# A change to a kernel

A Trainium2 kernel in raw Bass. Each change is traced through the code before it is run; then its result is given, and at the end why.

## The inputs

From the reference program:

~~~python
D_MODEL = 1024
BATCH = 1
SEQ = 256
DEPTH = 1
DEC_BATCH = 1
DEC_SEQ = 1024
PAST_LEN = 128
H_RET = 4
DK_RET = 128
DV_RET = 128
RET_CHUNK = 128
H_HG = 4
DK_HG = 128
DV_HG = 128
HG_CHUNK = 64
N_EXPERTS = 16
CAPACITY_FACTOR = 2
D_EXPERT = 2048
ROPE_BASE = 10000.0
NORM_EPS = 1e-6
RET_QK = H_RET * DK_RET
RET_V = H_RET * DV_RET
HG_K = H_HG * DK_HG
HG_V = H_HG * DV_HG
COL_SIZES = [RET_QK, RET_QK, RET_V, RET_V, HG_K, HG_V, HG_K, HG_K, HG_V, D_MODEL, D_MODEL]
D_IN = int(sum(COL_SIZES))
kernel_name = "hybrid_bidir_retention_hgrn2_ec_moe"
_drawn_inputs = setup_inputs
def setup_inputs(seed: int = 0) -> dict:
    key = jax.random.key(seed)
    ks = jax.random.split(key, 24)
    nrm = lambda k, shape, scale: jax.random.normal(k, shape, jnp.float32) * scale
    gain = lambda k, shape: 1.0 + 0.01 * jax.random.normal(k, shape, jnp.float32)
    L, D = DEPTH, D_MODEL
    return {
        "x_prompt": nrm(ks[0], (BATCH, SEQ, D), 1.0),
        "x_sample": nrm(ks[1], (DEC_BATCH, DEC_SEQ, D), 1.0),
        "c_prompt": nrm(ks[2], (BATCH, D), 1.0),
        "c_sample": nrm(ks[3], (DEC_BATCH, D), 1.0),
        "w_ada": nrm(ks[4], (L, D, 6 * D), 0.5 * D ** -0.5),
        "b_ada": nrm(ks[5], (L, 6 * D), 0.01),
        "g_pre1": gain(ks[6], (L, D)),
        "g_post1": gain(ks[7], (L, D)),
        "w_in": nrm(ks[8], (L, D, D_IN), D ** -0.5),
        "gn_ret": gain(ks[9], (L, RET_V)),
        "gn_hg": gain(ks[10], (L, HG_V)),
        "lb_logits": nrm(ks[11], (L + 1, HG_K), 0.5),
        "w_br_ret": nrm(ks[12], (L, RET_V, D), RET_V ** -0.5),
        "w_br_hg": nrm(ks[13], (L, HG_V, D), HG_V ** -0.5),
        "w_out": nrm(ks[14], (L, D, D), D ** -0.5),
        "g_pre2": gain(ks[15], (L, D)),
        "g_post2": gain(ks[16], (L, D)),
        "w_router": nrm(ks[17], (L, D, N_EXPERTS), D ** -0.5),
        "w_gate": nrm(ks[18], (L, N_EXPERTS, D, D_EXPERT), D ** -0.5),
        "w_up": nrm(ks[19], (L, N_EXPERTS, D, D_EXPERT), D ** -0.5),
        "w_down": nrm(ks[20], (L, N_EXPERTS, D_EXPERT, D), D_EXPERT ** -0.5),
    }
def setup_inputs(seed=0):
    import zlib
    import numpy as np
    out = dict(_drawn_inputs(seed))
    spreads = {}
    factors = {'g_pre1': 2.843,
     'g_post1': 3.163,
     'gn_ret': 6.272,
     'gn_hg': 5.029,
     'g_pre2': 2.682,
     'g_post2': 8.0}
    for name, (base, spread) in spreads.items():
        noise = np.random.default_rng([zlib.crc32(name.encode()), seed]).standard_normal(out[name].shape)
        drawn = base * np.exp(spread * noise) if base else spread * noise
        out[name] = __import__('jax').numpy.asarray(drawn.astype(out[name].dtype))
    for name, factor in factors.items():
        out[name] = (out[name] * factor).astype(out[name].dtype)
    return out
~~~

## The kernel

This version passes the check below. Parts that the changes do not touch are left out, as marked.

~~~python
from contextlib import ExitStack
import numpy as np
import concourse.bass as bass
from concourse import mybir
F32 = mybir.dt.float32
F32R = mybir.dt.float32r
U32 = mybir.dt.uint32
U8 = mybir.dt.uint8
ALU = mybir.AluOpType
ACT = mybir.ActivationFunctionType
AX_X = mybir.AxisListType.X
P = 128
D = 1024
KC = D // P
SEQS = (256, 1024)
NTOK = sum(SEQS)
NT = NTOK // P
# ... lines 18 to 27 left out
NE = 16
# ... lines 29 to 31 left out
BLKS = [(0, 512), (512, 512), (1024, 256)]
# ... lines 33 to 37 left out
def shape_constants():
# ... lines 39 to 55 left out
    masks = []
# ... lines 57 to 77 left out
def phase_modulation(nc, t):
    with ExitStack() as ctx:
        sb = lambda n, s, d=F32: ctx.enter_context(nc.sbuf_tensor(n, s, d))
        sems = []
        def sem(n):
            sems.append(ctx.enter_context(nc.semaphore("m_" + n)))
            return sems[-1]
        PER = 4
        PARTS = 3
        NJ = PARTS * PER
        QW = D // 4
        NW = 4
        NX = NT // 2
        COLS1 = 2 * PER
        x_sb = sb("x_sb", [P, NT, D])
# ... lines 93 to 97 left out
        bias = sb("bias", [P, PARTS, QW])
        mod = sb("mod", [P, PARTS, QW])
        post = sb("post", [P, QW])
        pre_cols = sb("pre_cols", [P, KC])
        lb_cols = sb("lb_cols", [P, 2, HEADS])
# ... lines 103 to 110 stand in the diff
        s_x = [sem(f"x{i}") for i in range(NX)]
        s_csilu, s_mod, s_modsb, s_col = sem("csilu"), sem("mod"), sem("modsb"), sem("col")
        s_cols, s_ss, s_var, s_rstd, s_xn = sem("cols"), sem("ss"), sem("var"), sem("rstd"), sem("xn")
# ... lines 114 to 120 stand in the diff
        def evacuate(eng, u):
            tl, hf = divmod(u, 2)
            g = TILE_GROUP[tl]
            eng.wait_ge(s_xt, u + 1)
            for c in range(4):
                cc = 4 * hf + c
                dst, src = t.hT[:, cc, tl * P:(tl + 1) * P], ps_x[u % 4][:, c * P:(c + 1) * P]
# ... lines 128 to 133 left out
        def tile_of(x, tl):
            return x[:, :, tl * P:(tl + 1) * P]
        blocks = ctx.enter_context(ExitStack())
        block = blocks.enter_context(nc.Block())
        @block.sync
        def _(sp):
            def load_w(j):
                if j >= NW:
                    sp.wait_ge(s_mod, j - NW + 1)
                sp.dma_start(w_ring[:, j % NW], w_ada[j // PER, j % PER]).then_inc(s_w[j % NW], 16)
# ... lines 144 to 153 stand in the diff
                o = 2 * i - FIRST_TILE[g]
                sp.dma_start(x_sb[:, 2 * i:2 * i + 2], rows[:, o:o + 2]).then_inc(s_x[i], 16)
# ... lines 156 to 183 stand in the diff
        def _(pe):
            def mod_rows(j):
                pe.wait_ge(s_w[j % NW], 16 * (j // NW + 1))
                v, i = divmod(j, PER)
                if i == 0 and v >= 2:
                    pe.wait_ge(s_modsb, v - 1)
                mm = ada_rows(pe, ps_mod[v % 2], c_pad, w_ring[:, j % NW], i)
                mm.then_inc(s_mod, 1)
            def columns():
                for v in range(2):
                    for h in range(2):
                        o = (2 * v + h) * P
                        mm = pe.transpose(ps_col[:, o:o + P], mod[:, v, h * P:(h + 1) * P], t.ident[:])
# ... lines 197 to 203 stand in the diff
                    cc = 4 * hf + c
                    mm = pe.transpose(ps_x[u % 4][:, c * P:(c + 1) * P], x_sb[:, tl, cc * P:(cc + 1) * P], t.ident[:])
                mm.then_inc(s_xt, 1)
            pe.wait_ge(s_csilu, 1)
            for j in range(COLS1):
                mod_rows(j)
# ... lines 210 to 220 stand in the diff
                act.dma_start(t.ident[:], t.c_ident).then_inc(s_small, 16)
                act.dma_start(pre_cols[:], t.g_pre1[0].rearrange("(c p) -> p c", p=P)).then_inc(s_small, 16)
# ... lines 223 to 227 left out
                for r in range(2):
                    act.dma_start(bias[r:P:32], t.b_ada[0][0:PARTS * D].rearrange("(v g x) -> g v x", g=4, x=QW)).then_inc(s_bias, 16)
                    act.dma_start(post[r:P:32], t.g_post1[0].rearrange("(g x) -> g x", x=QW)).then_inc(s_small, 16)
# ... lines 231 to 235 left out
            def squares(i):
                act.wait_ge(s_x[i], 16)
                for tl in (2 * i, 2 * i + 1):
                    act.drain()
                    act.activation(square[:, 0:D], x_sb[:, tl], ACT.Square,
                                   accum_out=ssum[:, tl:tl + 1]).then_inc(s_ss, 1)
            def root(i):
                act.wait_ge(s_var, i + 1)
                act.activation(ssum[:, 2 * i:2 * i + 2], ssum[:, 2 * i:2 * i + 2], ACT.Sqrt).then_inc(s_rstd, 1)
            def high(tl):
                act.wait_ge(s_xact, tl + 1)
                act.wait_ge(s_xdve, tl + 1)
# ... lines 248 to 270 stand in the diff
            pool.memset(c_pad[:], 0.0)
            pool.memset(bias[:], 0.0)
            pool.memset(post[:], 0.0)
            pool.drain()
            pool.sem_inc(s_zero, 1)
            for tl in range(1, NT, 2):
# ... lines 277 to 284 stand in the diff
                dve.wait_ge(s_lb, 2)
                dve.tensor_copy(t.head_cols[:, :, 0], lb_low[:])
# ... lines 287 to 289 left out
            def rows(v):
                dve.wait_ge(s_mod, PER * (v + 1))
                dve.tensor_tensor(mod[:, v], ps_mod[v % 2][:, 0:QW], bias[:, v], ALU.add).then_inc(s_modsb, 1)
            def scale_shift(scale, shift):
                dve.wait_ge(s_col, 1)
                for r in range(2):
                    sh, sc = (ps_col[:, 2 * P * x:2 * P * (x + 1)].rearrange("p (h g r) -> p g h r", h=2, g=4)[:, :, :, r]
# ... lines 297 to 302 left out
                dve.sem_inc(s_cols, 1)
            def gate_row(v):
                dve.drain()
                dve.tensor_tensor(post[:], mod[:, v], post[:], ALU.mult).then_inc(s_rows, 1)
            def norm(i):
                v = ssum[:, 2 * i:2 * i + 2]
                dve.wait_ge(s_ss, 2 * i + 2)
                dve.tensor_scalar(v, v, 1.0 / D, EPS, ALU.mult, ALU.add)
                dve.drain()
                dve.reciprocal(v, v).then_inc(s_var, 1)
# ... lines 313 to 353 stand in the diff
        psum = lambda n: ctx.enter_context(nc.psum_tensor(n, [P, 512], F32))
        t.head_sems = []
        def sem(n):
            t.head_sems.append(ctx.enter_context(nc.semaphore("h_" + n)))
            return t.head_sems[-1]
        rot, masks, leaves, ones = t.rot, t.masks, t.leaves, t.ones
        w_raw, w_low, w_high = t.w_raw, t.w_low, t.w_high
        h_high, h_low = t.h_high, t.h_low
# ... lines 362 to 386 left out
        rqdT = key_dec[:].rearrange("p d t x -> p d (t x)")
        tmp = rk_dec[:].rearrange("p d t x -> p (d t x)")[:, 0:512]
# ... lines 389 to 395 stand in the diff
        s_w = [sem(f"w{i}") for i in range(3)]
        s_high, s_low = sem("high"), sem("low")
        s_a, s_aact, s_adve = sem("a"), sem("aact"), sem("adve")
# ... lines 399 to 404 left out
        s_rec, s_sqrt, s_norm, s_out = sem("rec"), sem("sqrt"), sem("norm"), sem("out")
# ... lines 406 to 409 left out
        units = [(k, b) for k in ("ff", "fb", "q", "ih", "vr") for b in range(3)]
# ... lines 411 to 478 left out
        def bank_a(u):
            return ps_a[u % NA]
# ... lines 481 to 484 left out
        block = ctx.enter_context(nc.Block())
        @block.sync
        def _(sp):
            def load(n, k):
                before = former(n, k)
                if before is not None:
                    sp.wait_ge(s_a, unit_of(before[0], *last_unit[groups[before[1]]]) + 1)
                src = w_in[column_group[k], n] if n < HEADS else t.w_zv[first_gates[k][1]][first_gates[k][0]]
                sp.dma_start(w_raw[:, slot_of[k]], src).then_inc(s_w[slot_of[k]], 16)
# ... lines 494 to 499 stand in the diff
                sp.dma_start(ret_c[:], t.c_ret[n]).then_inc(s_in, 16)
# ... lines 501 to 506 left out
                for k in ("ff", "q", "fb"):
# ... lines 508 to 515 left out
        def _(pe):
            def project(n, kind, b):
                u = unit_of(n, kind, b)
                bank = bank_a(u)
                if u >= NA:
                    evacuated(pe, u - NA)
# ... lines 522 to 537 left out
                mm.then_inc(s_a, 1)
# ... lines 539 to 615 left out
            def outputs(n, mixer, pr, values, qd, st):
                for g in range(3):
# ... lines 618 to 620 left out
                    for x in range(m):
# ... lines 622 to 628 left out
                        for k, (lhs, rhs) in enumerate(ops):
                            mm = pe.matmul(bank_s(n, su)[:, x * P:(x + 1) * P], lhs, rhs,
# ... lines 631 to 643 stand in the diff
                    project(n, "q", b)
                project(n, "ih", 0)
# ... lines 646 to 648 left out
                project(n, "ih", 1)
                turn_values(n, "ih", 0)
                scores(n, 2)
                project(n, "ih", 2)
                turn_values(n, "ih", 1)
                project(n, "vr", 0)
                turn_values(n, "ih", 2)
                scores(n, 3)
                project(n, "vr", 1)
                turn_values(n, "vr", 0)
                scores(n, 4)
                project(n, "vr", 2)
                turn_values(n, "vr", 1)
                project(n, "qk", 0)
                turn_values(n, "vr", 2)
                scores(n, 5)
                project(n, "qk", 1)
# ... lines 666 to 703 left out
        def _(act):
            def high(n, k):
# ... lines 706 to 708 left out
                act.activation(w_high[:, s], w_raw[:, s], ACT.Copy).then_inc(s_high, 1)
            def forget(n, d, b):
                u = unit_of(n, "fb" if d else "ff", b)
                o, m = BLKS[b]
                act.wait_ge(s_a, u + 1)
# ... lines 714 to 721 left out
            def keep_values(n, kind, b):
                u = unit_of(n, kind, b)
                o, m = BLKS[b]
                act.wait_ge(s_a, u + 1)
# ... lines 726 to 738 left out
            def gate(n, kind, b):
                u = unit_of(n, kind, b)
                o, m = BLKS[b]
                act.wait_ge(s_a, u + 1)
# ... lines 743 to 792 left out
            def root(n, mixer):
                act.wait_ge(s_rec, 2 * n + mixer + 1)
                act.activation(rstd[:, mixer], rstd[:, mixer], ACT.Sqrt).then_inc(s_sqrt, 1)
            act.sem_inc(s_high, 1)
# ... lines 797 to 866 left out
            for b, (o, m) in enumerate(BLKS):
                u = unit_of(HEADS, "ff", b)
                act.wait_ge(s_a, u + 1)
# ... lines 870 to 872 left out
        def _(pool):
            for n in range(HEADS):
                for tl in range(NT):
                    x, p = tl % 2, tl // 2
                    pool.wait_ge(s_rm, n * NT + tl + 1)
                    if p >= 1:
                        pool.wait_ge(s_kd, 2 * (n * NT + tl - 1))
                        pool.wait_ge(s_t, turned(n, "qk", p - 1) + 1)
                    mc, ms = (m12[:, k].rearrange("p (a h x) -> p a h x", a=2, h=2) for k in range(2))
                    o = qk[:, x].rearrange("p a (h x) -> p a h x", h=2)
                    pool.tensor_tensor(o[:, :, 0], mc[:, :, 0], ms[:, :, 1], ALU.subtract)
                    pool.tensor_tensor(o[:, :, 1], ms[:, :, 0], mc[:, :, 1], ALU.add).then_inc(s_rot, 1)
        @block.vector
        def _(dve):
# ... lines 887 to 906 left out
            def keep_queries(n, b):
                u = unit_of(n, "q", b)
                o, m = BLKS[b]
                dve.wait_ge(s_a, u + 1)
# ... lines 911 to 913 left out
            def sub(n, i):
# ... lines 915 to 941 left out
                dve.sem_inc(s_sub, 1)
            def mul(n, i):
# ... lines 944 to 962 left out
                dve.sem_inc(s_mul, 1)
# ... lines 964 to 981 left out
            def spread(n):
# ... lines 983 to 985 left out
                dve.sem_inc(s_prob, 1)
            def rotate(n, p, x):
                u = unit_of(n, "qk", p)
                tl = 2 * p + x
                dve.wait_ge(s_a, u + 1)
# ... lines 991 to 1000 left out
                dve.sem_inc(s_rm, 1)
            def chain(n, su0, st, decay, between={}):
                for k in range(4):
# ... lines 1004 to 1016 left out
                    dve.sem_inc(s_sfree, 1)
                    if k in between:
                        rotate(n, *between[k])
                dve.sem_inc(s_state, 1)
# ... lines 1021 to 1026 left out
            def ret_probs(n):
# ... lines 1028 to 1034 left out
                dve.sem_inc(s_prob, 1)
# ... lines 1036 to 1065 left out
            def gate_outputs(n, mixer):
# ... lines 1067 to 1076 left out
                dve.sem_inc(s_out, 1)
            dve.sem_inc(s_low, 1)
            for k in ("fb", "q"):
                low(0, k)
                dve.sem_inc(s_low, 1)
            for n in range(HEADS):
                if n >= 1:
                    gate_outputs(n - 1, 0)
                    low(n, "fb")
                    dve.sem_inc(s_low, 1)
                    gate_outputs(n - 1, 1)
                    low(n, "q")
                    dve.sem_inc(s_low, 1)
# ... lines 1090 to 1092 left out
                dve.sem_inc(s_low, 1)
# ... lines 1094 to 1106 left out
                dve.sem_inc(s_low, 2)
# ... lines 1108 to 1115 left out
                dve.sem_inc(s_low, 1)
# ... lines 1117 to 1134 left out
                dve.sem_inc(s_low, 1)
# ... lines 1136 to 1141 left out
                dve.sem_inc(s_low, 1)
# ... lines 1143 to 1146 left out
                dve.sem_inc(s_low, 1)
# ... lines 1148 to 1154 left out
def split_products(pe, out, w_high, w_low, x_high, x_low, start, stop):
    pe.matmul(out, w_high, x_high, start=start, stop=False)
    pe.matmul(out, w_high, x_low, start=False, stop=False)
    return pe.matmul(out, w_low, x_high, start=False, stop=stop)
# ... lines 1159 to 1161 left out
def phase_branch_gates(nc, t):
    with ExitStack() as ctx:
        sb = lambda n, s, d=F32: ctx.enter_context(nc.sbuf_tensor(n, s, d))
        sem = lambda n: ctx.enter_context(nc.semaphore("z_" + n))
        w_raw, w_low, w_high = t.w_raw, t.w_low, t.w_high
# ... lines 1167 to 1174 left out
        QW = D // 4
# ... lines 1176 to 1179 left out
        ps_mod, ps_col = (ctx.enter_context(nc.psum_tensor(n, [P, 512], F32)) for n in ("ps_zm", "ps_zc"))
        s_wa = [sem(f"wa{i}") for i in range(2)]
        s_zero, s_pad, s_vec, s_ada, s_rows, s_col = (sem(n) for n in ("zero", "pad", "vec", "ada", "rows", "col"))
        w_ada = t.w_ada[0].rearrange("(p k) (v n) -> v k p n", k=KC, v=6)
        block = ctx.enter_context(nc.Block())
        @block.sync
        def _(sp):
            def load_a(j):
                if j >= 2:
                    sp.wait_ge(s_ada, j - 1)
                sp.dma_start(w_a[:, j % 2], w_ada[3 + j // KC, j % KC]).then_inc(s_wa[j % 2], 16)
# ... lines 1191 to 1202 left out
            for r in range(2):
                sp.dma_start(bias[r:P:32], t.b_ada[0][3 * D:5 * D].rearrange("(v g x) -> g v x", g=4, x=QW)).then_inc(s_vec, 16)
            with nc.allow_non_contiguous_dma(reason="a vector into columns, once"):
                sp.dma_start(pre_cols[:], t.g_pre2[0].rearrange("(c p) -> p c", p=P)).then_inc(s_vec, 16)
            load_a(0)
            load_a(1)
            for s in t.head_sems:
                sp.sem_clear(s)
# ... lines 1211 to 1220 stand in the diff
        @block.gpsimd
        def _(pool):
            pool.memset(c_pad[:], 0.0)
            pool.memset(bias[:], 0.0)
            pool.drain()
            pool.sem_inc(s_zero, 1)
        @block.tensor
        def _(pe):
            def ada(j):
                pe.wait_ge(s_wa[j % 2], 16 * (j // 2 + 1))
                if j == KC:
                    pe.wait_ge(s_rows, 1)
                k = j % KC
                for g in range(4):
                    mm = pe.matmul(ps_mod[32 * g:32 * g + 32, 0:QW], c_pad[:, k], w_a[:, j % 2, g * QW:(g + 1) * QW],
                                   start=(k == 0), stop=(k == KC - 1), tile_position=(0, 32 * g))
                mm.then_inc(s_ada, 1)
            def columns():
                pe.wait_ge(s_rows, 2)
                for v in range(2):
                    for h in range(2):
                        o = (2 * v + h) * P
                        mm = pe.transpose(ps_col[:, o:o + P], mod[:, v, h * P:(h + 1) * P], t.ident[:])
                mm.then_inc(s_col, 1)
            for k in range(1, NG):
# ... lines 1246 to 1248 left out
                for b, (o, m) in enumerate(BLKS):
                    u = 3 * (k - 1) + b
                    if u >= NB:
                        pe.wait_ge(s_sig, u - NB + 1)
                    for c in range(KC):
# ... lines 1254 to 1264 stand in the diff
            def high(k):
                s = SLOT[k % 3]
                if k >= 3:
                    act.wait_ge(s_w[k % 3], 16 * ((k - 3) // 3 + 1))
                act.activation(w_high[:, s], w_raw[:, s], ACT.Copy).then_inc(s_high, 1)
# ... lines 1270 to 1272 left out
            for k in range(1, NG):
                for b, (o, m) in enumerate(BLKS):
# ... lines 1275 to 1282 left out
        def _(dve):
            def rows(v):
                dve.wait_ge(s_ada, KC * (v + 1))
                dve.tensor_tensor(mod[:, v], ps_mod[:, 0:QW], bias[:, v], ALU.add).then_inc(s_rows, 1)
            def scale_shift():
                dve.wait_ge(s_col, 1)
                for r in range(2):
                    sh, sc = (ps_col[:, 2 * P * x:2 * P * (x + 1)].rearrange("p (h g r) -> p g h r", h=2, g=4)[:, :, :, r]
# ... lines 1291 to 1294 left out
                                             op0=ALU.add, op1=ALU.mult)
            for k in range(2, NG):
# ... lines 1297 to 1309 stand in the diff
        sb = lambda n, s, d=F32: ctx.enter_context(nc.sbuf_tensor(n, s, d))
        sem = lambda n: ctx.enter_context(nc.semaphore("g_" + n))
# ... lines 1312 to 1316 left out
        ps = [[ctx.enter_context(nc.psum_tensor(f"ps_g{i}{k}", [P, 512], F32)) for k in range(2)] for i in range(2)]
# ... lines 1318 to 1320 left out
        block = ctx.enter_context(nc.Block())
        @block.sync
        def _(sp):
            def load_sig(u):
                o, m = BLKS[u % 3]
# ... lines 1326 to 1333 left out
            sp.dma_start(t.gate1[:], t.gates_dram[0].unsqueeze(0).to_broadcast([P, 2, D])).then_inc(t.s_next, 16)
# ... lines 1335 to 1342 left out
        def _(pe):
            for u in range(NU):
                n, b = divmod(u, 3)
                o, m = BLKS[b]
                if u >= 2:
                    pe.wait_ge(s_free, u - 1)
                if b == 0:
                    pe.wait_ge(s_blow, n + 1)
                for z in range(2):
                    if n == 0:
                        pe.wait_ge(s_ylow, 2 * b + z + 1)
                    for c in range(HEADS):
                        mm = split_products(pe, ps[u % 2][z][:, 0:m], t.w_br_high[:, n % 2, z, c], t.w_br_low[:, n % 2, z, c],
                                            t.yT_high[:, 1 - z, c, o:o + m], t.yT_low[:, 1 - z, c, o:o + m],
                                            c == 0, c == HEADS - 1)
                mm.then_inc(s_mm, 1)
        @block.scalar
        def _(act):
            def rows_high(b, z):
                o, m = BLKS[b]
                act.activation(t.yT_high[:, 1 - z, :, o:o + m], t.yT[:, 1 - z, :, o:o + m], ACT.Copy).then_inc(s_yhigh, 1)
            def branch_high(o):
                if o % 2 == 0:
                    act.wait_ge(t.s_branch, 64 + 32 * (o // 2))
                else:
                    act.wait_ge(t.s_branch1, 32 * (o // 2 + 1))
                act.activation(t.w_br_high[:, o % 2], t.w_br[:, o % 2], ACT.Copy).then_inc(s_bhigh, 1)
            branch_high(0)
            for b in range(3):
                for z in range(2):
                    rows_high(b, z)
            for o in range(1, KC):
                branch_high(o)
        @block.vector
        def _(dve):
            def rows_low(b, z):
                o, m = BLKS[b]
                dve.wait_ge(s_yhigh, 2 * b + z + 1)
                dve.tensor_tensor(t.yT_low[:, 1 - z, :, o:o + m], t.yT[:, 1 - z, :, o:o + m], t.yT_high[:, 1 - z, :, o:o + m],
                                  ALU.subtract).then_inc(s_ylow, 1)
            def branch_low(o):
                dve.wait_ge(s_bhigh, o + 1)
                dve.tensor_tensor(t.w_br_low[:, o % 2], t.w_br[:, o % 2], t.w_br_high[:, o % 2], ALU.subtract).then_inc(s_blow, 1)
            def parts(u):
# ... lines 1387 to 1395 left out
                dve.sem_inc(s_part, 1)
# ... lines 1397 to 1410 left out
        def _(pool):
            for u in range(NU):
                o, m = BLKS[u % 3]
                pool.wait_ge(s_part, u + 1)
                pool.tensor_tensor(t.mergedT[:, u // 3, o:o + m], part[:, u % 2, 0, 0:m],
                                   part[:, u % 2, 1, 0:m], ALU.add).then_inc(s_add, 1)
def phase_residual(nc, t):
    with ExitStack() as ctx:
        sb = lambda n, s, d=F32: ctx.enter_context(nc.sbuf_tensor(n, s, d))
        sem = lambda n: ctx.enter_context(nc.semaphore("r_" + n))
        psum = lambda n: ctx.enter_context(nc.psum_tensor(n, [P, 512], F32))
# ... lines 1422 to 1442 left out
        def rows(tl):
            g = TILE_GROUP[tl]
            o = (tl - FIRST_TILE[g]) * P
            return xs[g][o:o + P]
        block = ctx.enter_context(nc.Block())
        @block.sync
        def _(sp):
            for tl in range(2):
                sp.dma_start(x[:, tl], rows(tl)).then_inc(s_x[tl], 16)
# ... lines 1452 to 1454 left out
            for tl in range(NT):
                if 2 <= tl + 2 < NT:
                    if tl >= 1:
                        sp.wait_ge(s["x1"], tl)
                    sp.dma_start(x[:, (tl + 2) % 3], rows(tl + 2)).then_inc(s_x[(tl + 2) % 3], 16)
# ... lines 1460 to 1471 left out
        def _(pool):
            pool.memset(zero[:], 0.0).then_inc(s["zero"], 1)
            for tl in range(NT):
                pool.wait_ge(s["scaled"], tl + 1)
                pool.wait_ge(s_x[tl % 3], 16 * (tl // 3 + 1))
                pool.tensor_tensor(x1[:, tl % 3], x1[:, tl % 3], x[:, tl % 3], ALU.add).then_inc(s["x1"], 1)
# ... lines 1478 to 1528 left out
        def _(act):
            def squares(tl):
                act.wait_ge(s["o"], tl + 1)
                for hf in range(2):
                    ins = act.activation(junk[:, hf * 512:(hf + 1) * 512], ps_o[tl % 2][hf][:], ACT.Square,
                                         accum_out=ss[:, 0, tl, hf:hf + 1])
                ins.then_inc(s["ss"], 1)
                act.wait_ge(s["var"], tl + 1)
                act.activation(std[:, 0, tl:tl + 1], var[:, 0, tl:tl + 1], ACT.Sqrt).then_inc(s["std"], 1)
            def norm(tl):
                act.wait_ge(s["x1"], tl + 1)
                act.drain()
                act.activation(junk[:], x1[:, tl % 3], ACT.Square, accum_out=ss[:, 1, tl, 0:1]).then_inc(s["ss2"], 1)
                act.wait_ge(s["var2"], tl + 1)
                act.activation(std[:, 1, tl:tl + 1], var[:, 1, tl:tl + 1], ACT.Sqrt)
                act.drain()
                if tl >= 2:
                    act.wait_ge(s_nd[tl % 2], 16 * (tl // 2))
                    act.wait_ge(s["t"], 2 * (tl - 1))
                act.activation(normed[:, tl % 2], x1[:, tl % 3], ACT.Identity, scale=std[:, 1, tl:tl + 1]).then_inc(s["n"], 1)
# ... lines 1549 to 1579 left out
        def _(dve):
            def split(tl):
# ... lines 1582 to 1588 left out
                dve.tensor_tensor(m_low[:, tl % 2], raw, cut[:, tl % 2], ALU.subtract).then_inc(s["mlow"], 1)
# ... lines 1590 to 1598 left out
            def scaled(tl):
# ... lines 1600 to 1610 left out
                dve.sem_inc(s["scaled"], 1)
# ... lines 1612 to 1625 left out
            for c in range(KC):
                dve.wait_ge(s["wohigh"], c + 1)
                dve.tensor_tensor(t.w_out_low[:, c], t.w_out_raw[:, c], t.w_out_high[:, c], ALU.subtract).then_inc(s["wolow"], 1)
# ... lines 1629 to 1667 left out
SPLIT = 4
# ... lines 1669 to 1679 left out
def phase_choice(nc, t):
    with ExitStack() as ctx:
        sb = lambda n, s, d=F32: ctx.enter_context(nc.sbuf_tensor(n, s, d))
        sem = lambda n: ctx.enter_context(nc.semaphore("c_" + n))
        CS, CP = CAPS[1], CAPS[0]
# ... lines 1685 to 1695 left out
        first = sb("first", [P, NE])
# ... lines 1697 to 1700 left out
        PER, QW = 4, D // 4
        w_a = sb("w_ada_c", [P, PER, 2, D])
        c_pad = sb("c_pad_c", [P, KC, 32])
        bias, post, row = (sb(n, [P, QW]) for n in ("bias_c", "post_c", "row_c"))
        s_wa = [sem(f"wa{i}") for i in range(PER)]
        s_zero, s_pad, s_rows, s_m, s_mc, s_gate, s_gstore = (sem(n) for n in ("zero", "pad", "rows", "m", "mc", "gate", "gstore"))
        w_ada = t.w_ada[0][:, 5 * D:6 * D].rearrange("(p i k) n -> i p k n", i=PER, k=2)
        s_a, s_flip, s_f, s_t, s_cols, s_b = (sem(n) for n in ("a", "flip", "f", "t", "cols", "b"))
        block = ctx.enter_context(nc.Block())
# ... lines 1710 to 1732 left out
        def _(act):
            act.wait_ge(s_zero, 1)
            act.activation(c_pad[:, :, 0:2], t.c_silu[:], ACT.Copy).then_inc(s_pad, 1)
            act.wait_ge(s_m, 1)
            act.activation(row[:], ps_m[:, 0:QW], ACT.Copy).then_inc(s_mc, 1)
        @block.gpsimd
        def _(pool):
            pool.memset(c_pad[:], 0.0)
            pool.memset(bias[:], 0.0)
            pool.memset(post[:], 0.0)
            pool.drain()
            pool.sem_inc(s_zero, 1)
            pool.wait_ge(s_rows, 64)
            pool.wait_ge(s_mc, 1)
            pool.tensor_tensor(row[:], row[:], bias[:], ALU.add)
            pool.drain()
            pool.tensor_tensor(row[:], row[:], post[:], ALU.mult).then_inc(s_gate, 1)
# ... lines 1750 to 1808 left out
def phase_experts(nc, t):
    CS, CP = CAPS[1], CAPS[0]
    with ExitStack() as ctx:
        sb = lambda n, s, d=F32: ctx.enter_context(nc.sbuf_tensor(n, s, d))
        sem = lambda n: ctx.enter_context(nc.semaphore("e_" + n))
        psum = lambda n: ctx.enter_context(nc.psum_tensor(n, [P, 512], F32))
        w_high, w_low = (sb(n, [P, SPLIT, 2048], F32R) for n in ("we_high", "we_low"))
# ... lines 1816 to 1818 left out
        xp = sb("xp", [P, 2, KC, CP])
# ... lines 1820 to 1827 left out
        ps_h, ps_x = psum("ps_eh"), psum("ps_ex")
# ... lines 1829 to 1832 left out
        s_rows, s_xt, s_xev, s_xh, s_xl = sem("rows"), sem("xt"), sem("xev"), sem("xh"), sem("xl")
        s_oact, s_odve, s_oprompt = sem("oact"), sem("odve"), sem("oprompt")
        s_add, s_stored, s_last = sem("add"), sem("stored"), sem("last")
# ... lines 1836 to 1841 left out
        block = ctx.enter_context(nc.Block())
        @block.sync
        def _(sp):
            sp.dma_start(t.gate2[:], t.gates_dram[1].unsqueeze(0).to_broadcast([P, 2, D])).then_inc(s_last, 16)
            for s in range(RAW, NPW):
                kind, b, i = PIECES_W[s - RAW]
                sp.wait_ge(s_low, s - RAW + 1)
                sp.wait_ge(s_pg if kind == "gu" else s_pd, b + 1)
                load_piece(sp, t, s)
            sp.wait_ge(s_pg, NBLK)
            sp.dma_start(t.x1_sb, t.x1_dram.rearrange("(t p) d -> p t d", p=P)).then_inc(s_last, 16)
            sp.wait_ge(s_last, 32)
# ... lines 1854 to 1885 left out
        def _(pe):
            def turn_x(e, r):
                n = 3 * e + r
                if r == 0:
                    pe.wait_ge(s_rows, 32 * (e + 1))
# ... lines 1891 to 1987 left out
        def _(act):
            def high(s):
# ... lines 1990 to 1992 left out
                act.activation(w_high[:, s % SPLIT], t.ring[:, s % RAW], ACT.Copy).then_inc(s_high, 1)
# ... lines 1994 to 2035 left out
        def _(dve):
            def low(s):
                dve.wait_ge(s_high, s + 1)
                dve.tensor_tensor(w_low[:, s % SPLIT], t.ring[:, s % RAW], w_high[:, s % SPLIT], ALU.subtract).then_inc(s_low, 1)
            def hidden_low(b):
# ... lines 2041 to 2043 left out
                dve.tensor_tensor(hT_low[:], ps_h[:].rearrange("p (k n) -> p k n", k=4), hT_high[:], ALU.subtract).then_inc(s_htl, 1)
# ... lines 2045 to 2056 left out
            def x_low(e, r):
                if r < 2:
                    dve.wait_ge(s_xh, 2 * e + r + 1)
                    dve.tensor_tensor(xs_low[:, e % 2, 4 * r:4 * r + 4], xs[:], xs_high[:, e % 2, 4 * r:4 * r + 4],
                                      ALU.subtract).then_inc(s_xl, 1)
# ... lines 2062 to 2099 left out
def phase_output(nc, t):
    with ExitStack() as ctx:
        sb = lambda n, s, d=F32: ctx.enter_context(nc.sbuf_tensor(n, s, d))
        sem = lambda n: ctx.enter_context(nc.semaphore("o_" + n))
# ... lines 2104 to 2110 left out
        block = ctx.enter_context(nc.Block())
        @block.sync
        def _(sp):
            for k in range(NT // 2):
                sl = slice(2 * k, 2 * k + 2)
                sp.dma_start(moe[:, sl], t.moe_dram.rearrange("(t p) d -> p t d", p=P)[:, sl]).then_inc(t.s_ring[k], 16)
            for tl in range(NT):
                g = TILE_GROUP[tl]
                o = (tl - FIRST_TILE[g]) * P
                sp.wait_ge(s_y, tl + 1)
                sp.dma_start(outs[g][o:o + P], x1[:, tl]).then_inc(s_st, 16)
            sp.wait_ge(s_st, 16 * NT)
        @block.scalar
        def _(act):
            def root(tl):
                act.wait_ge(s_var, tl + 1)
                act.activation(ss[:, tl:tl + 1], ss[:, tl:tl + 1], ACT.Sqrt).then_inc(s_std, 1)
            for tl in range(NT):
                act.wait_ge(t.s_ring[tl // 2], pieces[tl // 2] + 16)
                act.drain()
                act.activation(junk[:], moe[:, tl], ACT.Square, accum_out=ss[:, tl:tl + 1]).then_inc(s_ss, 1)
                if tl >= 1:
                    root(tl - 1)
            root(NT - 1)
# ... lines 2135 to 2157 left out
def build_program(nc, ins, outs):
# ... lines 2159 to 2168 left out
    t.gates_dram = scratch("gates_dram", (2, 2, D))
# ... lines 2170 to 2177 left out
    with ExitStack() as ctx:
# ... lines 2179 to 2184 left out
        with ExitStack() as mix:
            with ExitStack() as later:
                t.mergedT = later.enter_context(nc.sbuf_tensor("mergedT", [P, KC, NTOK], F32))
                with nc.sbuf_tensor("w_out_raw", [P, KC, D], F32) as t.w_out_raw:
# ... lines 2189 to 2191 left out
            t.h_high = mix.enter_context(nc.sbuf_tensor("h_high", [P, KC, NTOK], F32R))
            with nc.sbuf_tensor("hT", [P, KC, NTOK], F32) as t.hT:
                pass
            t.h_low = mix.enter_context(nc.sbuf_tensor("h_low", [P, KC, NTOK], F32R))
            with ExitStack() as later:
                t.w_br_high = later.enter_context(nc.sbuf_tensor("w_br_high", [P, 2, 2, HEADS, P], F32R))
                t.part = later.enter_context(nc.sbuf_tensor("part", [P, 2, 2, 512], F32))
            with ExitStack() as later:
                t.cut = later.enter_context(nc.sbuf_tensor("cut_m", [P, 2, KC, P], F32))
                t.m_high, t.m_low = (later.enter_context(nc.sbuf_tensor(n, [P, 2, KC, P], F32R)) for n in ("m_high", "m_low"))
            with nc.sbuf_tensor("w_raw", [P, 3, KC, P], F32) as t.w_raw:
                pass
            t.w_low = mix.enter_context(nc.sbuf_tensor("w_low", [P, 3, KC, P], F32R))
            t.w_high = mix.enter_context(nc.sbuf_tensor("w_high", [P, 3, KC, P], F32R))
            ZA = NCOLG * HEADS * P
            t.w_zv = t.w_in[0][:, ZA:ZA + 2 * D].rearrange("(c p) (z o x) -> z o p c x", p=P, z=2, o=KC)
            with ExitStack() as heads:
                hsb = lambda n, s, d=F32: heads.enter_context(nc.sbuf_tensor(n, s, d))
                with nc.sbuf_tensor("square", [P, D], F32) as t.square:
                    pass
                t.rot = hsb("rot", [P, SEQS[1] // P, 2, 64])
# ... lines 2213 to 2220 stand in the diff
            t.w_r = mix.enter_context(nc.sbuf_tensor("w_r", [P, KC, NE], F32))
            t.s_branch = mix.enter_context(nc.semaphore("branch"))
            t.s_branch1 = mix.enter_context(nc.semaphore("branch1"))
            t.s_next = mix.enter_context(nc.semaphore("next"))
            with ExitStack() as branch:
                with nc.sbuf_tensor("w_br", [P, 2, 2, HEADS, P], F32) as t.w_br:
# ... lines 2227 to 2261 left out
~~~

## The check

Each version is built for the chip and then run in the instruction-level simulator with its race detector on. The run must end, and the outputs must be finite and agree with the reference within bounds. A version can fail by a data race, a semaphore race, a deadlock, NaN or inf, wrong values, a read of memory that it has not written, or a refusal by the build. The simulator fills memory that was never written with NaN and refuses most reads of bytes that still belong to an earlier tile. The race detector takes semaphore waits and drains, with what follows from them, as order. Queue order serves between TensorE's matmuls and transposes, except in the row-tile case below; on another engine it does not order a compute instruction's write after an earlier compute instruction's read, whatever the distance. It also counts as data races, when nothing orders them, two engines on one PSUM bank and 32-partition quadrant, reads included; two matmuls from different row tiles of one tiling mode into one bank and quadrant; and two Pool instructions in which different Q7 cores both read or both write the same 16 partitions, the cores being counted from each operand's start partition. A wait on an engine's compute instruction covers its earlier compute instructions. Most reads of SBUF or PSUM bytes last written under another tensor's name are refused, padding included.

## Change 1, to the kernel above

~~~diff
--- before.py
+++ after.py
@@ -103,8 +103,7 @@
         lb_diff = sb("lb_diff", [P, HEADS])
         lb_low = sb("lb_low", [P, HEADS])
         gn_cols = sb("gn_cols", [P, 2, HEADS])
-        ps_mod = [ctx.enter_context(nc.psum_tensor(f"ps_mod{i}", [P, 512], F32)) for i in range(2)]
-        ps_col = ctx.enter_context(nc.psum_tensor("ps_col", [P, 512], F32))
+        ps_mod0 = ctx.enter_context(nc.psum_tensor("ps_mod0", [P, 512], F32))
         ps_x = [ctx.enter_context(nc.psum_tensor(f"ps_x{i}", [P, 512], F32)) for i in range(4)]
         s_c, s_bias, s_small, s_masks = sem("c"), sem("bias"), sem("small"), sem("masks")
         s_w = [sem(f"w{i}") for i in range(NW)]
@@ -114,7 +113,8 @@
         s_xt, s_xact, s_xdve = sem("xt"), sem("xact"), sem("xdve")
         s_hh, s_zero = sem("hh"), sem("zero")
         s_rows, s_lb, s_gstore, s_head = sem("rows"), sem("lb"), sem("gstore"), sem("head")
-        s_whigh, s_first = sem("whigh"), sem("first")
+        s_whigh, s_first, s_xp, s_hl = sem("whigh"), sem("first"), sem("xp"), sem("hl")
+        ps_mod, ps_col = [ps_mod0, ps_x[2]], ps_x[3]
         NSMALL = 8
         w_ada = t.w_ada[0].rearrange("(p i k) (v n) -> v i p k n", i=PER, k=2, v=6)
         w_in = t.w_in[0][:, 0:NCOLG * HEADS * P].rearrange("(c p) (g h x) -> g h p c x", p=P, g=NCOLG, h=HEADS)
@@ -144,10 +144,6 @@
             with nc.allow_non_contiguous_dma(reason="vectors into columns, once"):
                 for g, c in enumerate((t.c_prompt, t.c_sample)):
                     sp.dma_start(c_raw[:, :, g], c[0].rearrange("(p k) -> p k", k=KC)).then_inc(s_c, 16)
-                load_w(0)
-                load_w(1)
-                load_w(2)
-                load_w(3)
             def load_x(i):
                 g = TILE_GROUP[2 * i]
                 rows = (t.x_prompt, t.x_sample)[g][0].rearrange("(t p) d -> p t d", p=P)
@@ -156,28 +152,27 @@
             def load_head(k):
                 sp.dma_start(t.w_raw[:, k], w_in[(FF, FB, QH)[k], 0]).then_inc(s_head if k else s_first, 16)
             load_x(0)
-            load_w(4)
-            load_w(5)
+            load_w(0)
             load_x(1)
+            load_w(1)
+            load_x(2)
+            load_w(2)
+            load_x(3)
+            load_w(3)
+            load_x(4)
             load_head(0)
-            load_w(6)
-            load_w(7)
-            for i in range(2, NX):
-                load_x(i)
-            load_w(8)
+            for j in range(4, NJ):
+                load_w(j)
             load_head(1)
-            load_w(9)
             load_head(2)
-            load_w(10)
-            load_w(11)
-            sp.wait_ge(s_rows, 1)
-            for r in range(2):
-                sp.dma_start(t.gates_dram[0][r].rearrange("(g x) -> g x", x=QW), post[r:P:32]).then_inc(s_gstore, 16)
             sp.dma_start(t.leaves[:], t.c_leaves).then_inc(s_head, 16)
             sp.wait_ge(s_ss, NT)
             sp.dma_start(t.rot[:], t.c_rot).then_inc(s_head, 16)
             sp.wait_ge(s_xt, 2)
             sp.dma_start(x_sb[:, 0, 0:3 * 32].rearrange("p (m x) -> p m x", x=32), t.c_masks).then_inc(s_masks, 16)
+            sp.wait_ge(s_rows, 1)
+            for r in range(2):
+                sp.dma_start(t.gates_dram[0][r].rearrange("(g x) -> g x", x=QW), post[r:P:32]).then_inc(s_gstore, 16)
             sp.wait_ge(s_gstore, 32)
             sp.wait_ge(s_head, 16 * (2 + 2))
         @block.tensor
@@ -197,7 +192,9 @@
                 mm.then_inc(s_col, 1)
             def turn(u):
                 tl, hf = divmod(u, 2)
-                pe.wait_ge(s_xn, tl + 1)
+                pe.wait_ge(s_xp if tl % 2 else s_xn, tl // 2 + 1)
+                if u == 3:
+                    pe.wait_ge(s_cols, 1)
                 if u >= 4:
                     pe.wait_ge(s_xact if u % 2 == 0 else s_xdve, (u - 4) // 2 + 1)
                 for c in range(4):
@@ -210,11 +207,21 @@
             pe.wait_ge(s_small, 16 * NSMALL)
             pe.wait_ge(s_modsb, 2)
             columns()
+            def project(b):
+                o, m = BLKS[b]
+                pe.wait_ge(s_hl, (o + m) // P)
+                for c in range(KC):
+                    split_products(pe, t.ps_a[b][:, 0:m], t.w_high[:, 0, c], t.w_low[:, 0, c],
+                                   t.h_high[:, c, o:o + m], t.h_low[:, c, o:o + m], c == 0, c == KC - 1)
             for tl in range(NT):
                 turn(2 * tl)
                 turn(2 * tl + 1)
-                if tl >= NT - PER:
-                    mod_rows(COLS1 + tl - (NT - PER))
+                if 2 <= tl < 2 + PER:
+                    mod_rows(COLS1 + tl - 2)
+                if tl == 6:
+                    project(0)
+            project(1)
+            project(2)
         @block.scalar
         def _(act):
             with nc.allow_non_contiguous_dma(reason="vectors into columns, once"):
@@ -248,23 +255,18 @@
                 act.activation(tile_of(t.h_high, tl), tile_of(t.hT, tl), ACT.Copy).then_inc(s_hh, 1)
             act.wait_ge(s_lb, 1)
             act.activation(lb_low[:], lb_diff[:], ACT.Sigmoid).then_inc(s_lb, 1)
-            squares(0)
-            root(0)
+            for i in range(NX):
+                squares(i)
+                if i >= 1:
+                    root(i - 1)
+            root(NX - 1)
             act.wait_ge(s_first, 16)
             act.activation(t.w_high[:, 0], t.w_raw[:, 0], ACT.Copy).then_inc(s_whigh, 1)
-            squares(1)
-            root(1)
             act.wait_ge(s_cols, 1)
             for tl in range(NT):
                 evacuate(act, 2 * tl)
                 if tl >= 1:
                     high(tl - 1)
-                i = tl // 2 + 2
-                if i < NX:
-                    if tl % 2 == 0:
-                        squares(i)
-                    else:
-                        root(i)
             high(NT - 1)
         @block.gpsimd
         def _(pool):
@@ -277,8 +279,7 @@
                 pool.wait_ge(s_rstd, tl // 2 + 1)
                 pool.tensor_scalar(x_sb[:, tl], x_sb[:, tl], ssum[:, tl:tl + 1], None, ALU.mult)
                 pool.drain()
-                pool.wait_ge(s_xn, tl)
-                pool.sem_inc(s_xn, 1)
+                pool.sem_inc(s_xp, 1)
         @block.vector
         def _(dve):
             def head_columns():
@@ -313,41 +314,35 @@
                 dve.wait_ge(s_rstd, i + 1)
                 dve.tensor_scalar(x_sb[:, 2 * i], x_sb[:, 2 * i], ssum[:, 2 * i:2 * i + 1], None, ALU.mult)
                 dve.drain()
-                if i >= 1:
-                    dve.wait_ge(s_xn, 2 * i)
                 dve.sem_inc(s_xn, 1)
             dve.memset(t.ones[:], 1.0)
             dve.wait_ge(s_bias, 32)
             def low(tl):
                 dve.wait_ge(s_hh, tl + 1)
-                dve.tensor_tensor(tile_of(t.h_low, tl), tile_of(t.hT, tl), tile_of(t.h_high, tl), ALU.subtract)
+                dve.tensor_tensor(tile_of(t.h_low, tl), tile_of(t.hT, tl), tile_of(t.h_high, tl), ALU.subtract).then_inc(s_hl, 1)
             dve.wait_ge(s_small, 16 * NSMALL)
             dve.tensor_sub(lb_diff[:], lb_cols[:, 0], lb_cols[:, 1]).then_inc(s_lb, 1)
-            rows(0)
             head_columns()
-            norm(0)
+            for i in range(NX):
+                norm(i)
             dve.wait_ge(s_whigh, 1)
             dve.tensor_tensor(t.w_low[:, 0], t.w_raw[:, 0], t.w_high[:, 0], ALU.subtract)
-            norm(1)
+            dve.drain()
+            rows(0)
             rows(1)
             scale_shift(t.scale1[:], t.shift1[:])
             for tl in range(NT):
                 evacuate(dve, 2 * tl + 1)
                 if tl >= 1:
                     low(tl - 1)
-                if tl % 2 == 1 and tl // 2 + 2 < NX:
-                    norm(tl // 2 + 2)
-            rows(2)
-            gate_row(2)
+                if tl == 8:
+                    rows(2)
+                    gate_row(2)
+                    dve.wait_ge(s_masks, 16)
+                    dve.tensor_copy(t.masks[:], x_sb[:, 0, 0:3 * 32].rearrange("p (m x) -> p m x", x=32))
             low(NT - 1)
-            dve.wait_ge(s_masks, 16)
-            dve.tensor_copy(t.masks[:], x_sb[:, 0, 0:3 * 32].rearrange("p (m x) -> p m x", x=32))
         blocks.close()
-        with nc.Block() as block:
-            @block.sync
-            def _(sp):
-                for s in sems:
-                    sp.sem_clear(s)
+        t.first_sems = sems
 def phase_heads(nc, t):
     with ExitStack() as ctx:
         sb = lambda n, s, d=F32: ctx.enter_context(nc.sbuf_tensor(n, s, d))
@@ -389,7 +384,7 @@
         vT = {"ih": rqkT[:, 0], "vr": rqkT[:, 1]}
         ysb = rqkT[:].rearrange("p m (t x) -> p m t x", x=P)
         NA, NS = 3, 3
-        ps_a = [psum(f"ps_a{i}") for i in range(NA)]
+        ps_a = t.ps_a
         ps_s = [psum(f"ps_s{i}") for i in range(NS)]
         ps_t = [psum(f"ps_t{i}") for i in range(2)]
         s_in, s_store = sem("in"), sem("store")
@@ -494,6 +489,8 @@
             def store(n, m):
                 sp.wait_ge(s_out, 2 * n + m + 1)
                 sp.dma_start(t.yT_dram[m, n], gated_of[n % 2][:, 1 - m]).then_inc(s_store, 16)
+            for s in t.first_sems:
+                sp.sem_clear(s)
             for n in range(HEADS):
                 if n >= 1:
                     sp.wait_ge(s_state, 2 * n)
@@ -631,13 +628,14 @@
                                            start=(k == 0), stop=(k == len(ops) - 1))
                     mm.then_inc(s_y, 1)
             for n in range(HEADS):
-                project(n, "ff", 0)
                 if n >= 1:
+                    project(n, "ff", 0)
                     turn_outputs(n - 1, 0)
-                project(n, "ff", 1)
-                if n >= 1:
+                    project(n, "ff", 1)
                     turn_outputs(n - 1, 1)
-                project(n, "ff", 2)
+                    project(n, "ff", 2)
+                else:
+                    pe.sem_inc(s_a, 3)
                 for b in range(3):
                     project(n, "fb", b)
                 for b in range(3):
@@ -1211,10 +1209,9 @@
             for k in range(1, NG):
                 if k + 3 < NG:
                     load(k + 3)
-                if k <= KC:
-                    for j in (2 * k, 2 * k + 1):
-                        if j < 2 * KC:
-                            load_a(j)
+                if 3 <= k < 3 + KC - 1:
+                    load_a(2 * k - 4)
+                    load_a(2 * k - 3)
                 store(k)
             for i in range(3):
                 sp.wait_ge(s_store[i], 16 * len([k for k in range(1, NG) if k % 3 == i]))
@@ -1254,11 +1251,11 @@
                         mm = split_products(pe, ps[u % NB][:, 0:m], w_high[:, s, c], w_low[:, s, c],
                                             t.h_high[:, c, o:o + m], t.h_low[:, c, o:o + m], c == 0, c == KC - 1)
                     mm.then_inc(s_mm, 1)
-                    if k == 1 and b == 0:
+                    if k == 3 and b == 0:
                         pe.wait_ge(s_pad, 1)
-                    if k <= KC and b != 1:
-                        ada(2 * (k - 1) + b // 2)
-                    if k == KC + 2 and b == 0:
+                    if 3 <= k < 3 + KC and b != 1:
+                        ada(2 * (k - 3) + b // 2)
+                    if k == KC + 4 and b == 0:
                         columns()
         @block.scalar
         def _(act):
@@ -1297,13 +1294,12 @@
                 s = SLOT[k % 3]
                 dve.wait_ge(s_high, k - 1)
                 dve.tensor_tensor(w_low[:, s], w_raw[:, s], w_high[:, s], ALU.subtract).then_inc(s_low, 1)
-                if k == 2:
+                if k == KC // 2 + 4:
                     dve.wait_ge(s_vec, 48)
-                if k == KC // 2 + 2:
                     rows(0)
-                if k == KC + 2:
+                if k == KC + 4:
                     rows(1)
-                if k == KC + 4:
+                if k == KC + 6:
                     scale_shift()
 def phase_merge(nc, t):
     with ExitStack() as ctx:
@@ -2213,8 +2209,10 @@
                 t.masks = hsb("masks", [P, 3, 32], U8)
                 t.leaves = hsb("leaves", [P, 2, 32])
                 t.ones = hsb("ones", [P, P])
-                phase_modulation(nc, t)
-                phase_heads(nc, t)
+                with ExitStack() as banks:
+                    t.ps_a = [banks.enter_context(nc.psum_tensor(f"ps_a{i}", [P, 512], F32)) for i in range(3)]
+                    phase_modulation(nc, t)
+                    phase_heads(nc, t)
             with nc.sbuf_tensor("yT", [P, 2, HEADS, NTOK], F32) as t.yT:
                 pass
             t.yT_low = mix.enter_context(nc.sbuf_tensor("yT_low", [P, 2, HEADS, NTOK], F32R))
~~~

### Trace

1. The diff, hunk by hunk.
   - PSUM: `ps_mod` and `ps_col` go; `ps_mod0` is new, with `ps_mod[1]` = `ps_x[2]` and `ps_col` = `ps_x[3]`.
   - New semaphores `s_xp` and `s_hl`.
   - SP load order changes, and the gate store moves behind the mask load.
   - PE `turn` waits on `s_xp`/`s_xn`, and on `s_cols` at u = 3. A PE `project(b)` writes `t.ps_a[b]`. `mod_rows` 8..11 move to tl 2..5.
   - ACT does all squares and roots first. Pool and DVE raise separate counters. DVE runs all norms before `rows(0)`. Gate row and masks move to tl 8.
   - The clearing Block goes; `t.first_sems` is cleared in phase_heads.
   - phase_heads takes `t.ps_a` and replaces three n = 0 projections by `pe.sem_inc(s_a, 3)`.
   - In the branch gates, the ada work shifts by two k.
   - Banks are allocated around both phases.

2. PSUM space. Modulation holds 3 (`ps_a`) + 1 (`ps_mod0`) + 4 (`ps_x`) = 8 banks. Heads holds 3 + 3 (`ps_s`) + 2 (`ps_t`) = 8. Each [P, 512] F32 tensor is one 2 KiB bank, so both fit exactly. SBUF gains nothing.

3. Can a transpose overwrite `ps_mod[1]`? Units j = 4..7 accumulate v = 1 in `ps_x[2]`, all before any turn. PE waits `s_modsb` >= 2 before `columns()`, and the second increment rides on the `rows(1)` read. Turn u = 2 comes later on PE, so bank 2 is free.

4. Can a transpose overwrite `ps_col`? `columns()` writes `ps_x[3]` and DVE `scale_shift` reads it. Turn u = 3 is the first to write that bank and now has `pe.wait_ge(s_cols, 1)`. `dve.sem_inc(s_cols, 1)` ends scale_shift; the lines just before it are left out, and the same count already publishes `scale1` to ACT. Turn u = 7 waits `s_xdve` >= 2, which is the evacuation of u = 3. Bank 3 closes too.

5. `ps_mod0`: `mod_rows(8)` has v = 2, i = 0 and waits `s_modsb` >= 1, so `rows(0)` has read. The intervening turns use `ps_x` only, and no flag-clearing matmul enters bank `ps_mod0` while its group is open; the Trainium skill's PSUM page limits that clearing to the written bank and quadrants.

6. Is every weight load reachable? `load_w(0..3)` have no wait; `load_w(4)` waits `s_mod` >= 1; `load_w(11)` waits `s_mod` >= 8. PE produces 8 before needing DVE. `load_x` 0..4 covers NX = 5 and stands before those waits. Ring slot 3 receives j = 3, 7, 11, and PE waits 16, 32, 48.

7. Norm chain. ACT runs squares(0), squares(1), root(0), and so on up to root(4). DVE norm(0) needs `s_ss` >= 2 and raises `s_var` to 1; root(0) raises `s_rstd` to 1. Middle trip: norm(2) needs 6, root(2) follows squares(3). Last: norm(4) needs 10, root(4) needs `s_var` 5. No cycle. The scaling of a tile in place follows its square through this chain.

8. Split counters: tile 0 waits `s_xn` >= 1, tile 1 `s_xp` >= 1, tile 9 `s_xp` >= 5, tile 8 `s_xn` >= 5. Each counter has one engine, and a drain precedes each increment. Dropping the cross wait leaves no ambiguous increment.

9. Who writes the operands of `project`? ACT writes `w_high[:, 0]` and raises `s_whigh`; DVE waits, writes `w_low[:, 0]` over `w_raw[:, 0]`, drains, then does `rows(0)` with its `s_modsb` increment. PE has waited `s_modsb` >= 2, so both halves are ordered. `h_high` tile tl is behind `s_hh`, which DVE waits for before `low(tl)`; `s_hl` then rides on `h_low`. The waits are 4, 8 and 10 for the blocks of 512, 512 and 256 columns.

10. Does `project(0)` at tl = 6 block? It needs low(3), issued at DVE tl = 4 after evacuating u = 9. That needs `s_xt` >= 10, done at PE tl 4. `project(1)` needs low(7), at DVE tl 8, after u = 17, which PE turned earlier. `project(2)` needs low(9).

11. DVE at tl 8: `rows(2)` needs `s_mod` 12, which `mod_rows(11)` gives at PE tl 5. `gate_row` raises `s_rows`, then DVE waits `s_masks`. SP issues the mask load after `s_ss` >= 10 and `s_xt` >= 2, before its own `s_rows` wait. Had the store stayed first, DVE's order would still raise `s_rows` first. The masks overwrite `x_sb[:, 0]` after both transposes of tile 0. `rot` takes the 4096 bytes of `square` after all ten squares.

12. phase_heads, n = 0. The old units 0..2 used `bank_a(u)` = `ps_a[u % 3]`, the same banks as `t.ps_a[b]`, and the tensors stay allocated. Do the last matmuls precede the plain `sem_inc`, which sequencer increments alone do not guarantee per the Trainium skill's PSUM page? The block boundary `blocks.close()` stands between them, and DVE's last untagged writes before the change depended on that same boundary. `s_a` becomes 3; unit 3 increments to 4 and calls `evacuated(pe, 0)`, so bank 0 is not overwritten early. A reload of weight slot 0 waits `s_a` >= 3, and its readers finished before the boundary.

13. Clearing `first_sems` inside phase_heads: might the new h_ semaphores be the freed m_ ones? The allocator is not printed. `head_sems` are likewise cleared inside the next phase, after `load_a(0)` has a z_ increment in flight; immediate reuse would break that visible passing pattern. All DMA counters (`s_head` 64, `s_gstore` 32, `s_masks`, `s_first`, `s_x`, `s_w`, `s_c`, `s_bias`, `s_small`) are awaited before the boundary. A residual risk, not a shown fault.

14. Branch gates. SP k = 3 loads 2, 3; k = 6 loads 8, 9; k = 9 loads 14, 15. PE runs ada(0), ada(1) at k = 3 and ada(14), ada(15) at k = 10. ada(8) at k = 7 waits `s_rows` 1; DVE gives it at k = 8, after low(8), whose load SP issues at k = 5. ada(7) came at PE k = 6, so `s_ada` 8 is met. `rows(1)` and `columns()` are both at k = 12; scale_shift is at 14. The view `w_zv` has 2 x 8 = 16 groups, so k reaches 15 if NG is that count; its definition is left out. The `s_vec` 48 wait still precedes `rows(0)`.

15. Weighing. No printed line gives a certain fault. The riskiest new access is ACT reading `ps_a` after a bare PE increment, closed by the block boundary; next are the shared banks, closed by `s_modsb` 2 and `s_cols` 1. The forecast is a pass, with remaining doubt on semaphore reuse and on unprinted lines.

Verdict before the run: it passes the check (chance of passing: 82 in 100).

### Result

The version passed the check.

## Why change 1 passed

A near version failed with a data race:

~~~text
PsumBankConflict: PSUM bank conflict (core 0): DVE READ(ps_mod) and the earlier PE WRITE(ps_mod) both use PSUM bank 3, partitions 0-31, and nothing orders them: the earlier instruction is PE instruction #61 and engine DVE is only synchronized with PE instructions through #32.
Prior Instruction I-163 :  PE Matmult out=[dt.float32@ps_mod_set+256:[[512, 32], [1, 256]]] in=[dt.float32@w_ring_set+7168:[[8192, 128], [1, 256]], dt.float32@c_pad_set+224:[[256, 128], [1, 32]]] start_tensor_calc=False stop_tensor_calc=True tile_size=(128, 32) tile_position=(0, 0) 
[cut]
~~~

From that version to this one:

~~~diff
--- before.py
+++ after.py
@@ -104,6 +104,5 @@
         lb_low = sb("lb_low", [P, HEADS])
         gn_cols = sb("gn_cols", [P, 2, HEADS])
-        ps_both = ctx.enter_context(nc.psum_tensor("ps_mod", [P, 512], F32))
-        ps_mod = [ps_both[:, QW * i:QW * (i + 1)] for i in range(2)]
+        ps_mod0 = ctx.enter_context(nc.psum_tensor("ps_mod0", [P, 512], F32))
         ps_x = [ctx.enter_context(nc.psum_tensor(f"ps_x{i}", [P, 512], F32)) for i in range(4)]
         s_c, s_bias, s_small, s_masks = sem("c"), sem("bias"), sem("small"), sem("masks")
@@ -116,5 +115,5 @@
         s_rows, s_lb, s_gstore, s_head = sem("rows"), sem("lb"), sem("gstore"), sem("head")
         s_whigh, s_first, s_xp, s_hl = sem("whigh"), sem("first"), sem("xp"), sem("hl")
-        ps_col = ps_x[3]
+        ps_mod, ps_col = [ps_mod0, ps_x[2]], ps_x[3]
         NSMALL = 8
         w_ada = t.w_ada[0].rearrange("(p i k) (v n) -> v i p k n", i=PER, k=2, v=6)
~~~

The easiest break is the first modulation row. DVE's `rows(0)` waits only for `s_mod` 4 and then reads `ps_mod[0]`. PE does not wait for that read: in `mod_rows`, the `s_modsb` wait applies only for `v >= 2`, so units 4 to 7 (v = 1) may be writing meanwhile. What keeps this right is `ps_mod, ps_col = [ps_mod0, ps_x[2]], ps_x[3]`: the two rows lie in different banks.

The near version cut both rows from one [P, 512] F32 tensor, one bank. Its message fits that count. Four units of 2 x 4 matmuls make 32, the point DVE was synchronized through. Instruction #61 is in unit 7 and writes `ps_mod_set+256`, the second half. The columns are disjoint, but bank 3, partitions 0-31 are shared. The message counts that as a conflict, and the Trainium skill's PSUM page says collisions go by bank and quadrant, whatever the address.

The borrowed banks are safe later. PE waits for `s_modsb` 2 before `columns()` and any turn, so `rows(1)` has read `ps_x[2]`. At u = 3 it waits for `s_cols` 1 before overwriting `ps_x[3]`. Unit 8 returns to `ps_mod0` only after `s_modsb` 1.

On a chip. No chip run of this version is shown, and a pass in the simulator leaves that open.

The trace in hindsight. The forecast was right. Steps 3 to 5 decided it for the shared banks: `s_modsb` 2, `s_cols` 1, and `s_modsb` 1 before unit 8. The gap is that step 3 places units 4 to 7 in `ps_x[2]` and step 6 notes that PE produces 8 units without needing DVE, yet no step tests `rows(0)` reading during those writes; only the separate bank makes that safe. Step 13 rested on an allocator that is not printed, step 14 on the omitted definition of `NG`, and step 12 partly on omitted reload lines. The pass settles for the simulator the doubts on semaphore reuse and on the block boundary ordering the `ps_a` writes.

To carry over. When PSUM tensors are merged or lent to save banks, list each evacuation that overlaps later matmuls and check that the two use different banks or quadrants, or that a wait orders them; disjoint columns of one bank are not enough.
